# A change to a kernel

A Trainium2 kernel in Tile. Each change is traced through the code before it is run; then its result is given, and at the end why.

## The inputs

From the reference program:

~~~python
D_MODEL = 1024
BATCH = 1
SEQ = 512
DEPTH = 1
GRID_W = 64
CTX_LEN = 256
EPS = 1e-6
N_MOD = 6
SSD_EXPAND = 2
D_SSD = SSD_EXPAND * D_MODEL
SSD_HEADDIM = 64
SSD_HEADS = D_SSD // SSD_HEADDIM
SSD_GROUPS = 4
SSD_HPG = SSD_HEADS // SSD_GROUPS
SSD_STATE = 128
SSD_CONV = 3
SSD_CHUNK = 128
D_BC = SSD_GROUPS * SSD_STATE
D_XBC = D_SSD + 2 * D_BC
DT_MIN = 1e-3
DT_MAX = 1e-1
ATT_HEADS = 16
ATT_KV_HEADS = 4
ATT_GROUP = ATT_HEADS // ATT_KV_HEADS
ATT_HEADDIM = 64
WINDOW = 128
ATT_BLOCK = 128
D_Q = ATT_HEADS * ATT_HEADDIM
D_KV = ATT_KV_HEADS * ATT_HEADDIM
ROPE_BASE = 10000.0
D_FF = 2816
FFN_CONV = 3
N_BRANCH = 2
Z0 = 0
XBC0 = Z0 + D_SSD
DT0 = XBC0 + D_XBC
Q0 = DT0 + 2 * SSD_HEADS
K0 = Q0 + D_Q
V0 = K0 + D_KV
G0 = V0 + D_KV
D_IN = G0 + N_BRANCH * D_MODEL
kernel_name = 'hybrid_ssd_swa_convffn_dit_block'
_drawn_inputs = setup_inputs
def setup_inputs(seed: int = 0) -> dict:
    key = jax.random.key(seed)
    ks = jax.random.split(key, 24)
    f32 = jnp.float32
    def nrm(k, shape, scale):
        return jax.random.normal(k, shape, f32) * scale
    dt0 = jnp.exp(jax.random.uniform(ks[10], (DEPTH, 2, SSD_HEADS), f32,
                                     math.log(DT_MIN), math.log(DT_MAX)))
    return {
        'x': nrm(ks[0], (BATCH, SEQ, D_MODEL), 1.0),
        'c': nrm(ks[1], (BATCH, D_MODEL), 1.0),
        'ctx': nrm(ks[2], (BATCH, CTX_LEN, D_MODEL), 1.0),
        'c_ctx': nrm(ks[3], (D_MODEL,), 1.0),
        'w_mod': nrm(ks[4], (DEPTH, D_MODEL, N_MOD * D_MODEL), 0.5 * D_MODEL ** -0.5),
        'b_mod': nrm(ks[5], (DEPTH, N_MOD * D_MODEL), 0.01),
        'norm1_g': 1.0 + nrm(ks[6], (DEPTH, D_MODEL), 0.05),
        'norm2_g': 1.0 + nrm(ks[7], (DEPTH, D_MODEL), 0.05),
        'w_in': nrm(ks[8], (DEPTH, D_MODEL, D_IN), D_MODEL ** -0.5),
        'ssd_conv_w': nrm(ks[9], (DEPTH, SSD_CONV, D_XBC), SSD_CONV ** -0.5),
        'ssd_conv_b': nrm(ks[11], (DEPTH, D_XBC), 0.01),
        'ssd_dt_bias': dt0 + jnp.log(-jnp.expm1(-dt0)),
        'ssd_a_log': jnp.log(jax.random.uniform(ks[12], (DEPTH, 2, SSD_HEADS), f32, 1.0, 16.0)),
        'ssd_d': 1.0 + nrm(ks[13], (DEPTH, SSD_HEADS), 0.1),
        'ssd_norm_g': 1.0 + nrm(ks[14], (DEPTH, D_SSD), 0.05),
        'w_o_ssd': nrm(ks[15], (DEPTH, D_SSD, D_MODEL), D_SSD ** -0.5),
        'w_o_att': nrm(ks[16], (DEPTH, D_Q, D_MODEL), D_Q ** -0.5),
        'att_sink': nrm(ks[17], (DEPTH, ATT_HEADS), 0.5),
        'w_out': nrm(ks[18], (DEPTH, D_MODEL, D_MODEL), D_MODEL ** -0.5),
        'w_up': nrm(ks[19], (DEPTH, D_MODEL, 2 * D_FF), D_MODEL ** -0.5),
        'ffn_conv_w': nrm(ks[20], (DEPTH, FFN_CONV, 2 * D_FF), FFN_CONV ** -0.5),
        'ffn_conv_b': nrm(ks[21], (DEPTH, 2 * D_FF), 0.01),
        'w_down': nrm(ks[22], (DEPTH, D_FF, D_MODEL), D_FF ** -0.5),
        'final_g': 1.0 + nrm(ks[23], (D_MODEL,), 0.05),
    }
def setup_inputs(seed=0):
    import zlib
    import numpy as np
    out = dict(_drawn_inputs(seed))
    spreads = {}
    factors = {'ctx': 3.87,
     'b_mod': 5.243,
     'norm1_g': 4.355,
     'norm2_g': 3.575,
     'ssd_conv_b': 23.441,
     'ssd_d': 55.552,
     'ssd_norm_g': 6.632,
     'att_sink': 8.0,
     'ffn_conv_b': 8.0}
    for name, (base, spread) in spreads.items():
        noise = np.random.default_rng([zlib.crc32(name.encode()), seed]).standard_normal(out[name].shape)
        drawn = base * np.exp(spread * noise) if base else spread * noise
        out[name] = __import__('jax').numpy.asarray(drawn.astype(out[name].dtype))
    for name, factor in factors.items():
        out[name] = (out[name] * factor).astype(out[name].dtype)
    return out
~~~

## The kernel

This version passes the check below. Parts that the changes do not touch are left out, as marked.

~~~python
from contextlib import ExitStack
import numpy as np
import concourse.bass as bass
import concourse.tile as tile
from concourse import bacc, bass_utils, mybir
from concourse._compat import with_exitstack
F32 = mybir.dt.float32
F32R = mybir.dt.float32r
U8 = mybir.dt.uint8
AF = mybir.ActivationFunctionType
ALU = mybir.AluOpType
AX = mybir.AxisListType
PSUM = bass.MemoryType.PSUM
DRAM = bass.MemoryType.DRAM
P = 128
D = 1024
L = 512
LC = 256
KT = D // P
EPS = 1e-6
NFF = 22
# ... lines 22 to 25 left out
V_FG = 64
# ... lines 27 to 32 left out
def raw(ap):
    return ap.bitcast(F32)
@with_exitstack
def tile_hybrid_layer(
    ctx: ExitStack,
    tc: tile.TileContext,
    xT: bass.AP,
    ctxT: bass.AP,
    cc: bass.AP,
    vecs: bass.AP,
    dta: bass.AP,
    bc: bass.AP,
    wm1: bass.AP,
    wm2: bass.AP,
    w0: bass.AP,
    wk: bass.AP,
    wv: bass.AP,
    wq: bass.AP,
    wx: bass.AP,
    wz: bass.AP,
    wg: bass.AP,
    woa: bass.AP,
    wos: bass.AP,
    wout: bass.AP,
    wup: bass.AP,
    wdn: bass.AP,
    ident_d: bass.AP,
    cos_d: bass.AP,
# ... lines 61 to 66 stand in the diff
    nc = tc.nc
    V, S, G, T = nc.vector, nc.scalar, nc.gpsimd, nc.tensor
    cpool = ctx.enter_context(tc.tile_pool(name="cpool", bufs=1))
    wpool = ctx.enter_context(tc.tile_pool(name="wpool", bufs=2))
    hpool = ctx.enter_context(tc.tile_pool(name="hpool", bufs=1))
    tpool = ctx.enter_context(tc.tile_pool(name="tpool", bufs=2))
    dpool = ctx.enter_context(tc.tile_pool(name="dpool", bufs=1, space=DRAM))
    banks_ = {}
    def psum_pools(**sizes):
        if banks_:
            banks_["s"].close()
# ... lines 78 to 87 stand in the diff
        if dbg is not None and name in dbg:
            nc.sync.dma_start(dbg[name], ap)
    def accb():
        return bank("acc")
    def misb():
        return bank("mis")
    TMP = {"ta": 3, "tb": 2, "tc": 2, "te": 2, "tm": 1}
    def tmp(tag):
        return tpool.tile([P, 512], F32, tag=tag, name=tag, bufs=TMP[tag])
    src = {}
    for i, n in enumerate((3, 3, 2)):
        src["v", i] = wv[i, :, : n * 320], n * 320
    for i in range(2):
        src["k", i] = wk[i], 1024
    for i in range(8):
        src["q", i] = wq[i], 1024
        src["oa", i] = woa[i], 1024
# ... lines 105 to 112 stand in the diff
        src["z", i] = wz[i], 1024
        src["g", i] = wg[i], 1024
    for i in range(24):
# ... lines 116 to 121 stand in the diff
        nc.sync.dma_start(r[:, :n], a)
        return r, n
    def split(r, n, hi, lo):
        S.copy(hi[:, :n], r[:, :n])
        V.tensor_tensor(lo[:, :n], r[:, :n], raw(hi[:, :n]), ALU.subtract)
    ELSEWHERE = {}
    def load(key):
        r, n = load_raw(key)
        if key[0] == "m":
            return r
        if key in ELSEWHERE:
            hi, lo = ELSEWHERE[key]()
            split(r, n, hi, lo)
            return hi, lo
        hi = wpool.tile([P, 1024], F32R, tag="whi", name="whi", bufs=2)
        lo = wpool.tile([P, 1024], F32R, tag="wlo", name="wlo", bufs=2)
        split(r, n, hi, lo)
        return hi, lo
    def run(prog, early=None):
        seq = [k for keys, _ in prog for k in keys]
        have, nload, nuse = {}, 0, 0
        for keys, fn in prog:
# ... lines 144 to 155 left out
    def gemm(targets, w, nk=KT, m=P, k0=0, first=True, last=True, ks=None):
        hi, lo = w
        for k in range(nk) if ks is None else ks:
            wh, wl = hi[:, k * m : (k + 1) * m], lo[:, k * m : (k + 1) * m]
            a, b = first and k == 0, last and k == nk - 1
            for ps, xh, xl in targets:
                T.matmul(ps, wh, xh[:, k0 + k, :], start=a, stop=False)
                T.matmul(ps, wh, xl[:, k0 + k, :], start=False, stop=False)
            for ps, xh, xl in targets:
                T.matmul(ps, wl, xh[:, k0 + k, :], start=False, stop=b)
            if BETWEEN and k % 3 == 1:
                BETWEEN.pop(0)()
    ident = cpool.tile([P, P], F32, name="ident")
    vec = cpool.tile([P, NV], F32, name="vec")
    ccs = cpool.tile([P, KT, 2], F32, name="ccs")
    bcs = cpool.tile([P, 48], F32, name="bcs")
    nsink = cpool.tile([P, 16], F32, name="nsink")
    dtv = cpool.tile([P, 2], F32, name="dtv")
    sel = cpool.tile([P, P], U8, name="sel")
    ones = cpool.tile([P, P], F32, name="ones")
    rmsc = cpool.tile([P, 2], F32, name="rmsc")
    phalf = cpool.tile([P, 4], F32, name="phalf")
    csil = cpool.tile([P, KT, 2], F32, name="csil")
    half = cpool.tile([P, NV - V_CW], F32, name="half")
    a1 = cpool.tile([P, KT, 2], F32, name="a1")
    s1 = cpool.tile([P, KT, 2], F32, name="s1")
    bp1 = cpool.tile([P, KT], F32, name="bp1")
    mod2 = cpool.tile([P, 32], F32, name="mod2")
    ta_d = dpool.tile([8, P, L], F32, name="ta_d")
    ts_d = dpool.tile([8, P, L], F32, name="ts_d")
    zs_d = dpool.tile([16, P, L], F32, name="zs_d")
    ao_d = dpool.tile([8, P, L], F32, name="ao_d")
    yz_d = dpool.tile([16, P, L], F32, name="yz_d")
# ... lines 189 to 194 stand in the diff
        return half[:, base - V_CW + i : base - V_CW + i + 1]
    def rms_sums(ps, part, nblk, c, first, last, late=False):
        for i in range(nblk):
            m = T.matmul(
                ps[:, i : i + 1], part[:, i * P : (i + 1) * P], rmsc[:, c : c + 1],
                start=first and i == 0, stop=last, skip_group_check=True,
            )
            if i == 0 and late:
                tc.keep_in_program_order(m)
    def rms_root(ps, nblk, eps):
        rs = cpool.tile([P, 4], F32, tag="rs", name="rs", bufs=2)
        ms = cpool.tile([P, 4], F32, tag="ms", name="ms", bufs=2)
        V.tensor_scalar_add(ms[:, :nblk], ps[:, :nblk], eps)
        G.tensor_tensor(rs[:, :nblk], ms[:, :nblk], phalf[:, :nblk], ALU.pow)
        return rs
    def rms_spread(rs, nblk, late=False, new=None):
        pb = (new or misb)()
        for i in range(nblk):
            m = T.transpose(pb[:, i * P : (i + 1) * P], rs[:, i : i + 1].to_broadcast([P, P]), ident)
            if i == 0 and late:
                tc.keep_in_program_order(m)
        return pb
# ... lines 217 to 219 left out
        ps = (new or misb)()
# ... lines 221 to 224 left out
        return rms_spread(rms_sums_of(parts, nblk, c, eps, new), nblk, new=new)
# ... lines 226 to 229 left out
    hlh = hpool.tile([P, KT, L], F32R, tag="hlh", name="hlh")
    hll = hpool.tile([P, KT, L], F32R, tag="hll", name="hll")
# ... lines 232 to 242 left out
    first = {}
    gates = []
    with tc.tile_pool(name="spool", bufs=1) as sp:
# ... lines 246 to 257 left out
            r = sp.tile([P, 640], F32, tag="w0", name="w0", bufs=4)
# ... lines 259 to 279 left out
        S.activation(csil, ccs, AF.Tanh, scale=0.5)
# ... lines 281 to 307 left out
        def split_w(j):
            hi = sp.tile([P, 640], F32R, tag="w0h", name="w0h", bufs=2)
            lo = sp.tile([P, 640], F32R, tag="w0l", name="w0l", bufs=2)
            split(w0_raw[j], 640, hi, lo)
            return hi, lo
        def squares(x_, q, n, ks):
            for k in ks:
                sq = tmp(("ta", "tb")[k % 2])[:, :n] if k else q
# ... lines 316 to 324 left out
        def scaled(j):
# ... lines 326 to 332 left out
        def products(j, w, h, gs=range(NG)):
            st, en = j == 0, j in (NU - 1, KT - 1)
            for a, b in ((0, 0), (0, 1), (1, 0)):
                for i in gs:
                    T.matmul(
                        pg[i], w[a][:, i * P : (i + 1) * P], h[b], start=st and a + b == 0, stop=en and a == 1,
                        skip_group_check=True,
# ... lines 340 to 357 left out
        def spread(x, n):
            r[x] = in_sbuf(rms_spread(r[x], n, new=accb), n, "r_" + x)
# ... lines 360 to 383 left out
        rows = {}
# ... lines 385 to 428 left out
    def z_step(i):
        def fn(w):
            ps = accb()
            gemm([LAT(ps)], w)
            t = tmp("tb")
            S.activation(t, ps, AF.Tanh, scale=0.5)
            o = tmp("te")
            V.scalar_tensor_tensor(o, t, 1.0, ps, ALU.add, ALU.mult)
            nc.sync.dma_start(zs_d[i], o)
        return [("z", i)], fn
    def g_step(i):
        def fn(w):
            ps = accb()
            gemm([LAT(ps)], w)
            t = tmp("tb")
            S.activation(t, ps, AF.Tanh, scale=0.5)
            nc.sync.dma_start((ts_d if i < 8 else ta_d)[i % 8], t)
        return [("g", i)], fn
    macc = {}
    def m_step(i):
        cg, kk = i // 4, i % 4
        def fn(r):
            if kk == 0:
                macc[0] = tmp("tm")
            acc = macc[0]
            for u in range(2):
                k = 2 * kk + u
                sc = csil[:, k, 0:1]
                if k == 0:
# ... lines 458 to 464 stand in the diff
                z = slice(4 * cg, 4 * cg + 4)
                V.tensor_reduce(mod2[:, z], ps.rearrange("p (c q) -> p c q", c=4), axis=AX.X, op=ALU.add)
                V.tensor_tensor(mod2[:, z], mod2[:, z], vec[:, V_BMOD + 16 + 4 * cg : V_BMOD + 20 + 4 * cg], ALU.add)
        return [("m", i)], fn
    a2pool = ExitStack()
    a2p = a2pool.enter_context(tc.tile_pool(name="a2pool", bufs=1, reuse_waits="tile"))
    att_pool = ExitStack()
    attp = att_pool.enter_context(tc.tile_pool(name="attpool", bufs=1, side="right", reuse_waits="tile"))
    att = attp.tile([P, 8, L], F32, name="att")
# ... lines 474 to 478 left out
    def rope_swap(ps, sw, i, scale):
        d, s = ((0, 32), (32, 0), (64, 96), (96, 64))[i]
        S.activation(sw[d : d + 32, :], ps[s : s + 32, :], AF.Copy, scale=scale)
    def rope_cos(ps, scale):
        r = tmp("tb")
        V.scalar_tensor_tensor(r, ps, scale, cosb, ALU.mult, ALU.mult)
# ... lines 485 to 505 left out
    def k_step(t):
        def fn(w):
            pl, pc = accb(), accb()
            gemm([LAT(pl)], w)
            gemm([CTX(pc)], w)
            r, rc = rope(pl, -0.125), tmp("tc")
            S.activation(rc[:, :LC], pc[:, :LC], AF.Copy, scale=-0.125)
            for x, z in ((r, KL), (rc, KC)):
                k_high(x, t, z)
                k_low(x, t, z)
            k_double(t)
        return [("k", t)], fn
    Q, F = {}, {}
# ... lines 519 to 522 left out
    def q_low(r, t):
        q = Q[2 * t], Q[2 * t + 1]
        lo = tmp("tc").bitcast(F32R)
# ... lines 526 to 549 left out
    def q_step(t):
        def fn(w):
            ps = accb()
            gemm([LAT(ps)], w)
            q_split(ps, t)
# ... lines 555 to 558 left out
    psum_pools(acc=(2, 1), score=(1, 2), pt=(3, 1), po=(1, 1))
# ... lines 560 to 566 left out
    NEXT = {"PE": 0.0, "ACT": 0.095, "DVE": 0.083}
    def plan():
        todo = {e: sorted((a for a in ATOMS.values() if a["engine"] == e), key=lambda a: a["rank"]) for e in NEXT}
        left = {e: sum(not a["late"] for a in q) for e, q in todo.items()}
        free, last, order = {"PE": 0.0, "ACT": 1.9, "DVE": 1.0}, dict.fromkeys(NEXT, (0.0, True)), []
# ... lines 572 to 618 left out
    def block_atoms(n, turned):
        j, b = divmod(n, 4)
        k0, k1 = max(b - 1, 0) * P, min(b + 2, 4) * P
# ... lines 622 to 730 left out
    def product_atoms(g, key, accs):
        kind, t = key
# ... lines 733 to 752 left out
        def rope_part(f):
            scale = -0.125 if kind == "k" else 1.0
# ... lines 755 to 784 left out
        last, late = "G%s.7" % G_, g >= OLD
# ... lines 786 to 839 left out
    def tables():
        d, prev = {}, []
        def op(name, engine, cost, fn, needs=None, rank=2e7):
            atom("D" + name, engine, cost, ["D" + n for n in (prev[-1:] if needs is None else needs)], rank, fn, late=True)
            prev.append(name)
        def rows(a, x):
            return 64 * a + 32 * x, 64 * a + 32 * x + 32
        def begin():
# ... lines 848 to 851 left out
            d["tb"] = cpool.tile([P, 256], F32, name="tb")
# ... lines 853 to 929 left out
    def table_turns(d, turned):
# ... lines 931 to 936 left out
        def put(n, o):
# ... lines 938 to 941 left out
            for i, z in enumerate(o()):
                S.copy(z, ps[:, : z.shape[1], i, :] if n == "dt" else ps[:, : z.shape[1], :, i, :])
# ... lines 944 to 946 left out
        ):
            g = len(turned)
            turned.append("D" + n)
            atom("TD" + n, "PE", 0.33, ["D" + x, "l" + turned[g - 3]], -1.0, lambda n=n, m=m: turn(n, m), load=0.055, late=True)
            atom("lD" + n, "ACT", 0.6, ["TD" + n], -1.0, lambda n=n, o=o: put(n, o), late=True)
    def split_atoms():
        def put(k, x):
            if x[k] is None:
                x[k] = attp.tile([P, L], F32R, tag="q", name="q", bufs=7)
            if x is atth:
                S.copy(x[k], att[:, k, :])
            else:
                V.tensor_tensor(x[k], att[:, k, :], raw(atth[k]), ALU.subtract)
        for k in range(8):
            r = 16e3 + k if k > 5 else 12100 + 400 * k
            done = ["f%d" % (4 * (k // 2) + b) for b in range(4)]
            old = ["S%d.3" % (7, 7, 7, 11, 11, 11, 15, 15)[k]]
# ... lines 964 to 969 stand in the diff
    OLD = len(BESIDE)
    BESIDE += [("oa", i) for i in range(2, 6)] + [("z", 14)] + [("oa", i) for i in range(6, 8)]
    RAW = []
    fill = [z_step(i) for i in range(16)] + [g_step(i) for i in range(NG, 16)]
    n2, n3 = 15, 26
    turned, accs = turn_atoms(), []
    for n in range(16):
        block_atoms(n, turned)
    split_atoms()
    for g, key in enumerate(BESIDE):
        product_atoms(g, key, accs)
# ... lines 981 to 986 stand in the diff
            if not a["late"]:
                a["emit"]()
        a2pool.close()
        apool.close()
        tabp = bpool.enter_context(tc.tile_pool(name="tabp", bufs=1, reuse_waits="tile"))
        TX, TU = (tabp.tile([P, 4, 2, 32], F32, name=n) for n in ("TX", "TU"))
        TD = tabp.tile([P, 6, 2, 32], F32, name="TD")
        TT = tabp.tile([P, 4, 32], F32, name="TT")
        eT = tabp.tile([P, 64, 4], F32, name="eT")
        ep = epool.enter_context(tc.tile_pool(name="epool", bufs=1, reuse_waits="tile"))
# ... lines 997 to 999 left out
    psum_pools(mis=(5, 1), acc=(3, 1))
    epool.close()
    att_pool.close()
    bp = bpool.enter_context(tc.tile_pool(name="bpool", bufs=1, reuse_waits="tile"))
    def conv_half(ps, n, base_w, base_b, i, stride, o):
        S.activation(o[:, :n], ps[:, :n], AF.Identity, scale=hcol(base_w, stride + i), bias=hcol(base_b, i))
        V.scalar_tensor_tensor(o[:, 1:n], ps[:, 0 : n - 1], hcol(base_w, i), o[:, 1:n], ALU.mult, ALU.add)
        V.scalar_tensor_tensor(o[:, 0 : n - 1], ps[:, 1:n], hcol(base_w, 2 * stride + i), o[:, 0 : n - 1], ALU.mult, ALU.add)
    def conv_silu(ps, n, i, o):
        a = tmp("ta")
# ... lines 1010 to 1028 left out
    def proj_steps(g):
# ... lines 1030 to 1051 left out
        def x_fn(ct, w):
# ... lines 1053 to 1057 left out
            for pp, n, dst in ((pl, L, d["xs"]), (pc, LC, d["xsc"])):
                xl = tmp("tc")
# ... lines 1060 to 1074 left out
    def square(late=True):
# ... lines 1076 to 1079 left out
        else:
            tag = "th" if late or len(F["ssq"]) % 4 == 0 else "E"
            sq = bp.tile([P, 512], F32, tag=tag, name="sq", bufs=3 if tag == "E" else 1)
# ... lines 1083 to 1087 left out
    def ssd_steps(g):
# ... lines 1089 to 1105 left out
        def states():
# ... lines 1107 to 1119 left out
            def first():
# ... lines 1121 to 1134 left out
        def chunk_in(c):
# ... lines 1136 to 1146 left out
            tok = slice(c * P, (c + 1) * P)
            T.matmul(cb[:, :P], d["BT"][:, tok], d["CT"][:, tok], start=True, stop=True)
            cbd = bp.tile([P, 1], F32, tag="cbd", name="cbd", bufs=2)
            junk = bp.tile([P, P], F32, tag="junk", name="junk", bufs=1)
# ... lines 1151 to 1156 left out
            for q in range(2):
                E = bp.tile([P, 4, P], F32, tag="E", name="E", bufs=3)
# ... lines 1159 to 1170 left out
        def chunk_out(c):
            xs, y, coef = d["xs"], d["y"], d["coef"]
            tok = slice(c * P, (c + 1) * P)
# ... lines 1174 to 1235 left out
    cp = c1pool.enter_context(tc.tile_pool(name="c1pool", bufs=1, reuse_waits="tile"))
    ldt = [cp.tile([P, L], F32, name="ld%d" % i) for i in range(3)]
    yh, yl = [None] * 4, [None] * 4
# ... lines 1239 to 1242 left out
            t = tmp("ta") if k < 3 else ldt[k % 3] if k % 6 < 3 else cp.tile([P, L], F32, tag="ld", name="ld", bufs=3)
# ... lines 1244 to 1247 left out
    mh = hpool.tile([P, 8, L], F32R, tag="hlh", name="mh")
    ml = hpool.tile([P, 8, L], F32R, tag="hll", name="ml")
# ... lines 1250 to 1258 left out
        V.scalar_tensor_tensor(ts, ts, 1.0, F["rs"], ALU.add, ALU.mult)
# ... lines 1260 to 1270 left out
    def os_first(x):
        def fn(*w):
            if x == 0:
                F["os"] = accb(), accb()
            else:
                rows = [merge_rows(o) for o in range(2)]
            first = [(0, o, range(4)) for o in range(2)] if x else [(0, i % 2, (i // 2,)) for i in range(8)]
            with tc.manual_schedule(engines={mybir.EngineType.PE}):
                for u, o, ks in first + [(1, o, range(4, 8)) for o in range(2)]:
                    u += 2 * x
                    gemm([(F["os"][o], yh[u], yl[u])], w[o], k0=-4 * (u % 2), first=u == 0, last=u == 3, ks=ks)
                    if u == 2 and o:
                        F["rs"] = in_sbuf(rms_spread(F["rm"], 4), 4, "r_s")
            if x == 0:
                F["rm"] = rms_sums_of([ssq], 4, 1, 4.0 * EPS, late=True)
            else:
                for o, r in enumerate(rows):
                    merge(F["os"][o], *r, o)
        return [("os", x), ("os", 2 + x)], fn
    def os_step(o):
        def fn(w0, w1):
            ts, ta, ao = merge_rows(o)
            gates(ts, ta, ao)
            ps = accb()
            for u in range(4):
                gemm([(ps, yh[u], yl[u])], (w0, w1)[u // 2], k0=-4 * (u % 2), first=u == 0, last=u == 3, ks=range(4 * (u % 2), 4 * (u % 2) + 4))
            merge(ps, ts, ta, ao, o)
        return [("os", 2 * o), ("os", 2 * o + 1)], fn
    x1 = [hpool.tile([P, 4, L], F32, tag=t, name="x1") for t in ("hch", "hcl")]
    q2 = hpool.tile([P, L], F32, name="q2")
# ... lines 1301 to 1304 left out
    HL = L // 2
    HALF = [slice(0, HL), slice(HL, L)]
    def add_square(q, x, o):
        if o == 0:
            S.activation(q, x, AF.Square)
        else:
            sq = tmp("tc")
            S.activation(sq, x, AF.Square)
            V.tensor_tensor(q, q, sq, ALU.add)
    def half_gemm(ps, xh, xl, z, w, m, k0, nk, after={}):
        wh, wl = w
        for k in range(m):
            n, c = k0 + k, slice(k * P, (k + 1) * P)
            h, l = xh[:, n, z], xl[:, n, z]
            T.matmul(ps[:, :HL], wh[:, c], h, start=n == 0, stop=False)
            T.matmul(ps[:, :HL], wh[:, c], l, start=False, stop=False)
            T.matmul(ps[:, :HL], wl[:, c], h, start=False, stop=n == nk - 1)
            if n in after:
                after[n]()
    def half_sums(pf, q, u):
        rms_sums(pf[:, 2 * u : 2 * u + 2], q[:, HALF[u]], 2, 0, u == 0, False)
    def half_squares(parts):
        r = []
        for n, x in enumerate(parts):
            r.append(tmp("te" if n > 1 else "tc")[:, :HL])
            S.activation(r[-1], x, AF.Square)
        return r
    def half_root(pf, sqs, u):
        for n, sq in enumerate(sqs):
            rms_sums(pf[:, 2 * u : 2 * u + 2], sq, 2, 0, False, n == len(sqs) - 1)
        return rms_root(pf[:, 2 * u : 2 * u + 2], 2, EPS)
    def piece_in(tag):
        def fn():
            t = cp.tile([P, 2, 1024], F32R, tag=tag, name="wlast")
            return t[:, 0, :], t[:, 1, :]
# ... lines 1340 to 1342 left out
    def out_step(o):
        def fn(w):
            xt = tmp("te")
            nc.sync.dma_start(xt, xT[o // 2, :, (o % 2) * L : (o % 2 + 1) * L])
            ps = accb()
            gemm([(ps, mh, ml)], w)
            if o == 0:
                V.tensor_scalar_mul(g1h, mod2[:, 0:8], 0.5)
            xo = x1[o // 4][:, o % 4, :]
            V.scalar_tensor_tensor(xo, ps, g1h[:, o : o + 1], xt, ALU.mult, ALU.add)
            add_square(q2, xo, o)
        return [("out", o)], fn
    def out_last(*w):
# ... lines 1356 to 1358 left out
        pf = F["pf"] = misb()
        F["r2"] = []
        def root():
            F["rs2"] = half_root(pf, F["sq2"], 0)
        def spread():
            F["r2"].append(rms_spread(F["rs2"], 2))
        with tc.manual_schedule(engines={mybir.EngineType.PE}):
            for u, z in enumerate(HALF):
                for i in range(3):
                    after = {}
                    if u == 1:
                        after = {0: {5: root}, 1: {4: spread}}.get(i, {})
                    if i == 2:
                        after[2] = lambda u=u: half_sums(pf, q2, u)
                    ps = accb()
                    half_gemm(ps, mh, ml, z, w[i], 8, 0, 8, after)
                    x = x1[1][:, 1 + i, z]
                    V.scalar_tensor_tensor(x, ps[:, :HL], g1h[:, 5 + i : 6 + i], xt[i][:, z], ALU.mult, ALU.add)
                F["sq2"] = half_squares([x1[1][:, 1 + i, z] for i in range(3)])
    h2h, h2l = mh, ml
    def norm2_k(k, u):
        a, s, z = a2[:, k : k + 1], mod2[:, 8 + k : 9 + k], HALF[u]
        xr = tmp("tb")[:, :HL]
        V.scalar_tensor_tensor(xr, x1[k // 4][:, k % 4, z], a, F["r2"][u][:, :HL], ALU.mult, ALU.mult)
        S.activation(h2h[:, k, z], xr, AF.Identity, bias=s)
        if k % 2:
            t = tmp("ta")[:, :HL]
            S.activation(t, xr, AF.Identity, bias=s)
# ... lines 1387 to 1397 stand in the diff
        th = tmp("tb")
# ... lines 1399 to 1415 stand in the diff
            pa, pb = accb(), accb()
            if t == 0:
                with tc.manual_schedule(engines={mybir.EngineType.PE}):
                    def product(ps, w, k, u):
                        c, z, st, en = slice(k * P, (k + 1) * P), HALF[u], u == 0 and k == 0, k == KT - 1
                        for v, y in ((0, h2h), (1, h2h), (0, h2l)):
                            T.matmul(
                                ps[:, z], w[v][:, c], y[:, k, z],
                                start=st and v == 0 and y is h2h, stop=en and y is h2l, skip_group_check=True,
                            )
                    for k in range(KT):
                        norm2_k(k, 0)
                        if k == 2:
                            F["rs2"] = half_root(F["pf"], F["sq2"], 1)
                        if k == 5:
                            F["r2"].append(rms_spread(F["rs2"], 2))
                        product(pa, wa, k, 0)
                        product(pb, wb, k, 0)
                    for k in range(KT):
                        norm2_k(k, 1)
                        product(pa, wa, k, 1)
                        product(pb, wb, k, 1)
# ... lines 1438 to 1504 stand in the diff
        + [os_first(0), ([], lambda: y_split(range(12, 16))), os_first(1)]
        + weave([os_step(o) for o in range(2, 8)], msteps[8:18])
        + weave([out_step(o) for o in range(5)], msteps[18:24])
# ... lines 1508 to 1515 stand in the diff
    n = len(cols) // P
    k = w.shape[0] // P
    return np.ascontiguousarray(w[:, cols].reshape(k, P, n, P).transpose(2, 1, 0, 3).reshape(n, P, k * P))
def _per_channel(v):
    return v.reshape(-1, P).T
def pack(
    x, c, ctx, c_ctx, w_mod, b_mod, norm1_g, norm2_g, w_in, ssd_conv_w, ssd_conv_b, ssd_dt_bias, ssd_a_log, ssd_d,
    ssd_norm_g, w_o_ssd, w_o_att, att_sink, w_out, w_up, ffn_conv_w, ffn_conv_b, w_down, final_g,
):
    f = lambda a: np.asarray(a)
    x, c, ctx, c_ctx, w_mod, w_in = f(x), f(c), f(ctx), f(c_ctx), f(w_mod)[0], f(w_in)[0]
    w_o_ssd, w_o_att, w_out, w_up, w_down = f(w_o_ssd)[0], f(w_o_att)[0], f(w_out)[0], f(w_up)[0], f(w_down)[0]
    ca = np.ascontiguousarray
    z0, xbc0, dt0 = 0, 2048, 5120
    q0 = dt0 + 64
    k0, v0, g0 = q0 + 1024, q0 + 1280, q0 + 1536
    half = np.r_[0:16, 32:48, 16:32, 48:64]
    perm = lambda base, heads: np.concatenate([base + 64 * h + half for h in range(heads)])
    A = np.arange
    d = {}
    d["xT"] = ca(x[0].T.reshape(4, 2, P, L).transpose(0, 2, 1, 3).reshape(4, P, 2 * L))
    d["ctxT"] = ca(ctx[0].T.reshape(2, 4, P, LC).transpose(0, 2, 1, 3).reshape(2, P, 4 * LC))
    d["cc"] = ca(np.stack([c[0], c_ctx], 1).reshape(KT, P, 2).transpose(1, 0, 2))
    cw, fw = f(ssd_conv_w)[0], f(ffn_conv_w)[0]
    d["vecs"] = ca(
        np.concatenate(
            [_per_channel(f(a)) for a in (b_mod[0], norm1_g[0], norm2_g[0], final_g, ssd_norm_g[0])]
# ... lines 1543 to 1549 left out
    dta = np.stack([f(ssd_dt_bias)[0].reshape(64), f(ssd_a_log)[0].reshape(64)], 1).reshape(2, 1, 32, 2)
    d["dta"] = ca(np.repeat(dta, 2, axis=1).reshape(P, 2))
    d["bc"] = ca(np.concatenate([f(ssd_d)[0], f(att_sink)[0]]))
    d["wm1"] = ca(w_mod[:, :2048].reshape(2, 4, P, 2, KT, P).transpose(4, 0, 2, 1, 3, 5).reshape(16, P, 1024))
    d["wm2"] = ca(w_mod[:, 2048:].reshape(4, 2, P, 8, 512).transpose(3, 0, 2, 1, 4).reshape(8, 4, P, 1024))
    d["wq"] = _cols(w_in, perm(q0, 16))
    d["wk"] = _cols(w_in, perm(k0, 4))
    vdt = ca(w_in[:, np.r_[v0:g0, dt0:q0]].reshape(KT, P, 320).transpose(1, 0, 2)).reshape(P, KT * 320)
    d["wv"] = ca(np.pad(vdt, ((0, 0), (0, 320))).reshape(P, 3, 960).transpose(1, 0, 2))
    d["w0"] = ca(w_in[:, g0 : g0 + 640].reshape(KT, P, 640))
    d["wx"] = _cols(w_in, A(xbc0, dt0))
    d["wz"] = _cols(w_in, A(z0, xbc0))
    d["wg"] = _cols(w_in, A(g0, g0 + 2048))
    d["woa"] = _cols(w_o_att, A(1024))
# ... lines 1564 to 1570 stand in the diff
    ang = np.concatenate([(t // 64).astype(np.float32)[None] * inv[:, None], (t % 64).astype(np.float32)[None] * inv[:, None]])
    cos, sin = np.cos(ang).astype(np.float32), np.sin(ang).astype(np.float32)
    d["cos_d"] = ca(np.tile(cos, (4, 1)))
    d["sin_d"] = ca(np.tile(np.concatenate([-sin, sin]), (2, 1)))
    qq, kk = np.arange(P)[:, None], np.arange(384)[None]
    win = np.where((kk >= qq) & (kk <= qq + 256), 0.0, -NEG).astype(np.float32)
# ... lines 1577 to 1590 stand in the diff
~~~

## The check

Each version is built for the chip and then run in the instruction-level simulator with its race detector on. The run must end, and the outputs must be finite and agree with the reference within bounds. A version can fail by a data race, a semaphore race, a deadlock, NaN or inf, wrong values, a read of memory that it has not written, or a refusal by the build. The simulator fills memory that was never written with NaN and refuses most reads of bytes that still belong to an earlier tile. Tile gives a tile its slot at its first write; tiles of one tag take their slots in the order in which the code first writes them, while other ready work may be reordered; a deadlock over slots is found when the kernel is built.

## Change 1, to the kernel above

~~~diff
--- before.py
+++ after.py
@@ -61,6 +61,8 @@
     sin_d: bass.AP,
     win_d: bass.AP,
     sel_d: bass.AP,
+    bm: bass.AP,
+    fg: bass.AP,
     out: bass.AP,
     dbg=None,
 ):
@@ -78,10 +80,10 @@
         s = banks_["s"] = ExitStack()
         for name, (n, w) in sizes.items():
             pool = s.enter_context(tc.tile_pool(name="p" + name, bufs=n, space=PSUM, reuse_waits="tile"))
-            banks_[name] = pool, w
+            banks_[name] = pool, w, name
     def bank(name):
-        pool, w = banks_[name]
-        return pool.tile([P, 512 * w], F32, tag=name, name=name)
+        pool, w, tag = banks_[name]
+        return pool.tile([P, 512 * w], F32, tag=tag, name=tag)
     psum_pools(acc=(3, 1), mis=(5, 1))
     ctx.callback(lambda: banks_["s"].close())
     def dump(name, ap):
@@ -105,8 +107,6 @@
         src["out", i] = wout[i], 1024
         for u in range(2):
             src["os", 2 * i + u] = wos[i, :, u * 1024 : (u + 1) * 1024], 1024
-        for u, n in ((0, 8), (1, 8), (2, 6)):
-            src["dn", 3 * i + u] = wdn[i, :, u * 1024 : u * 1024 + n * P], n * P
         for u in range(4):
             src["m", 4 * i + u] = wm2[i, u], 1024
     for i in range(16):
@@ -116,6 +116,7 @@
         src["x", i] = wx[i], 1024
     for i in range(2 * NFF):
         src["up", i] = wup[i], 1024
+    src["dn", 0] = wdn[3, 0], 1024
     def load_raw(key):
         a, n = src[key]
         r = wpool.tile([P, 1024], F32, tag="raw", name="wraw", bufs=3)
@@ -189,6 +190,8 @@
     cs_d = dpool.tile([64, L], F32, name="cs_d")
     dt_d = dpool.tile([64, L + LC], F32, name="dt_d")
     tt_d = dpool.tile([64, 4], F32, name="tt_d")
+    wt_d = dpool.tile([4, 6, P, 1024], F32, name="wt_d")
+    sp_d = dpool.tile([3, 6, P, 2, 2, 256], F32, name="sp_d")
     def col(base, i):
         return vec[:, base + i : base + i + 1]
     def hcol(base, i):
@@ -458,7 +461,11 @@
                     V.tensor_scalar_mul(acc, r[:, 0:512], sc)
                 else:
                     V.scalar_tensor_tensor(acc, r[:, u * 512 : u * 512 + 512], sc, acc, ALU.mult, ALU.add)
-            if kk == 3:
+            if kk == 3 and cg > 5:
+                ps = misb()
+                T.matmul(ps, ones, acc, start=True, stop=True)
+                V.tensor_tensor(F["g2"][cg - 6], ps, F["g2"][cg - 6], ALU.add)
+            elif kk == 3:
                 ps = misb()
                 for c in range(4):
                     T.transpose(ps[:, c * P : (c + 1) * P], acc[:, c * P : (c + 1) * P], ident)
@@ -964,6 +971,16 @@
             atom("ah%d" % k, "ACT", 0.587, done + old + (["al4"] if k == 5 else []), r, lambda k=k: put(k, atth))
             old = ["S15.0"] if k == 5 else []
             atom("al%d" % k, "DVE", 0.687, ["ah%d" % k] + old, r, lambda k=k: put(k, attl))
+    def weight_sums():
+        n = 0
+        for dst, at, add in ((0, 0, False), (1, 3, False), (0, 1, True), (1, 1, True), (2, None, False), (2, 0, True), (3, None, False), (3, 2, True)):
+            for g in range(6):
+                x = wt_d[{2: 1, 3: 2}[dst], g] if at is None else wdn[at, g]
+                if add:
+                    i = nc.gpsimd.dma_start(wt_d[dst, g], x, accum_op=ALU.add)
+                else:
+                    i = nc.gpsimd.dma_start(wt_d[dst, g], x)
+                tc.keep_in_program_order(i)
     NP_ = 7
     BESIDE = [("q", 2), ("q", 3), ("z", 0), ("z", 1), ("k", 1), ("q", 4), ("z", 2), ("z", 3), ("q", 5), ("z", 4)]
     BESIDE += [("q", 6), ("z", 5), ("z", 6), ("q", 7)] + [("z", i) for i in range(7, 14)] + [("oa", 0), ("oa", 1)]
@@ -981,6 +998,7 @@
     table_turns(tables(), turned)
     order = plan()
     RAW.append(load_raw(BESIDE[0]))
+    weight_sums()
     bpool, epool = ExitStack(), ExitStack()
     with tc.manual_schedule(engines={mybir.EngineType.PE, mybir.EngineType.Activation, mybir.EngineType.DVE}):
         for a in order:
@@ -1387,11 +1405,15 @@
             G.tensor_tensor(h2l[:, k, z], t, raw(h2h[:, k, z]), ALU.subtract)
         else:
             V.scalar_tensor_tensor(h2l[:, k, z], xr, s, raw(h2h[:, k, z]), ALU.add, ALU.subtract)
+    NP2 = NFF // 2
     def close_c1():
         c1pool.close()
-        c2pool = ctx.enter_context(tc.tile_pool(name="c2pool", bufs=1, reuse_waits="tile"))
-        F["h"] = c2pool.tile([P, NFF, L], F32R, name="fh")
-        F["l"] = c2pool.tile([P, NFF, L], F32R, name="fl")
+        c2 = F["c2"] = ctx.enter_context(tc.tile_pool(name="c2pool", bufs=1, reuse_waits="tile"))
+        for n in ("xh", "xl", "yh", "yl"):
+            F[n] = c2.tile([P, 2, NP2, HL], F32R, tag=n, name="f" + n)
+        F["g2"] = [hpool.tile([P, L], F32, tag=t, name="g2") for t in ("q2", "rbc4")]
+        for c in range(2):
+            nc.sync.dma_start(F["g2"][c], bm[c].partition_broadcast(P))
     def up_first(pa, pb, t):
         a = tmp("ta")
         conv_half(pa, L, V_FW, V_FB, t, 44, a)
@@ -1399,17 +1421,43 @@
         S.activation(th, a, AF.Tanh)
         V.scalar_tensor_tensor(a, th, 1.0, a, ALU.add, ALU.mult)
         return a
+    def r2_(a):
+        return a.rearrange("p (u n) -> p u n", u=2)
+    def kept(x, h, l, p):
+        S.copy(F[h][:, :, p, :], r2_(x))
+        V.tensor_tensor(F[l][:, :, p, :], r2_(x), raw(F[h][:, :, p, :]), ALU.subtract)
+    def pair_operands(a, b, p):
+        g, j = divmod(p, 2)
+        a11, a21, a12, a22 = a[:, HALF[0]], a[:, HALF[1]], b[:, HALF[0]], b[:, HALF[1]]
+        hi, lo, n = (tpool.tile([P, L], F32R, tag="te", name="te", bufs=TMP["te"]) for _ in range(3))
+        u, v = tmp("tb"), tmp("tc")
+        V.tensor_tensor(u[:, HALF[0]], a11, a21, ALU.subtract)
+        V.tensor_tensor(u[:, HALF[1]], u[:, HALF[0]], a22, ALU.add)
+        V.tensor_tensor(v[:, HALF[0]], a12, u[:, HALF[1]], ALU.subtract)
+        V.tensor_tensor(v[:, HALF[1]], a21, a22, ALU.subtract)
+        kept(u, "xh", "xl", p)
+        kept(v, "yh", "yl", p)
+        S.copy(hi, b)
+        V.tensor_tensor(lo, b, raw(hi), ALU.subtract)
+        for i, x in enumerate((hi, lo)):
+            nc.sync.dma_start(sp_d[1:3, g, :, j, i, :].rearrange("u p n -> p u n"), raw(r2_(x)))
+        S.activation(n[:, HALF[0]], a11, AF.Copy, scale=-1.0)
+        V.scalar_tensor_tensor(n[:, HALF[1]], a11, -1.0, raw(n[:, HALF[0]]), ALU.mult, ALU.subtract)
+        nc.sync.dma_start(sp_d[0, g, :, j, :, :], raw(r2_(n)))
     def up_second(a, pb, t):
         b = tmp("tc")
         i = NFF + t
         S.activation(b, pb, AF.Identity, scale=col(V_FW, 44 + i), bias=col(V_FB, i))
         V.scalar_tensor_tensor(b[:, 1:], pb[:, :-1], col(V_FW, i), b[:, 1:], ALU.mult, ALU.add)
         V.scalar_tensor_tensor(b[:, :-1], pb[:, 1:], col(V_FW, 88 + i), b[:, :-1], ALU.mult, ALU.add)
-        V.tensor_tensor(a, a, b, ALU.mult)
-        S.copy(F["h"][:, t, :], a)
-        V.tensor_tensor(F["l"][:, t, :], a, raw(F["h"][:, t, :]), ALU.subtract)
+        if t % 2 == 0:
+            F["even"] = F["c2"].tile([P, L], F32, tag="even", name="even")
+            V.tensor_tensor(F["even"], a, b, ALU.mult)
+        else:
+            V.tensor_tensor(a, a, b, ALU.mult)
+            pair_operands(F["even"], a, t // 2)
     def far_piece():
-        return tuple(F[n][:, NFF - 2 : NFF, :].rearrange("p a b -> p (a b)") for n in ("h", "l"))
+        return tuple(F["c2"].tile([P, 1024], F32R, tag="ww", name="ww", bufs=2) for _ in range(2))
     ELSEWHERE["up", 1] = far_piece
     def up_step(t):
         def fn(wa, wb):
@@ -1438,67 +1486,138 @@
                 a = up_first(pa, pb, t)
             else:
                 gemm([(pa, h2h, h2l)], wa)
+                if t == NFF - 1:
+                    prepared(1)
                 a = up_first(pa, pb, t)
                 gemm([(pb, h2h, h2l)], wb)
             up_second(a, pb, t)
         return [("up", t), ("up", NFF + t)], fn
-    q3 = hpool.tile([P, L], F32, tag="q2", name="q3")
-    def down_step(o):
-        def fn(*w):
-            ps = accb()
-            for i, n in ((0, 8), (1, 8), (2, 6)):
-                gemm([(ps, F["h"], F["l"])], w[i], nk=n, k0=8 * i, first=i == 0, last=i == 2)
-            xo = x1[o // 4][:, o % 4, :]
-            V.scalar_tensor_tensor(xo, ps, mod2[:, 24 + o : 25 + o], xo, ALU.mult, ALU.add)
-            add_square(q3, xo, o)
-        return [("dn", 3 * o + i) for i in range(3)], fn
-    def down_last(*w):
-        pf = misb()
-        for u in range(2):
-            half_sums(pf, q3, u)
-        scaled, r = {}, {}
-        def finish(u):
-            z = HALF[u]
-            r3 = rms_spread(r["s"], 2)
-            if u:
-                r3s = tmp("tc")[:, :HL]
-                S.copy(r3s, rms_spread(r["s"], 2)[:, :HL])
-            for i, cs in enumerate(((0, 1), (2, 3), (4, 5), (6, 7))):
-                for c in cs:
-                    x = x1[c // 4][:, c % 4, z]
-                    if u and c in scaled:
-                        G.tensor_tensor(x, scaled[c], r3s, ALU.mult)
-                    else:
-                        V.scalar_tensor_tensor(x, x, col(V_FG, c), r3[:, :HL], ALU.mult, ALU.mult)
-                n, c = len(cs), cs[0]
-                (S if i % 2 else nc.sync).dma_start(
-                    out[c * P : (c + n) * P, z].rearrange("(a p) t -> p a t", a=n), x1[c // 4][:, c % 4 : c % 4 + n, z]
-                )
-                if c == 0:
-                    yield
-        def root():
-            r["s"] = half_root(pf, r["sq"], 0)
-        def spread():
-            r["f"] = finish(0)
-            next(r["f"])
-        def add(u):
-            xo = x1[1][:, 3, HALF[u]]
-            V.scalar_tensor_tensor(xo, ps[u][:, :HL], mod2[:, 31:32], xo, ALU.mult, ALU.add)
-            r["sq"] = half_squares([xo])
-        for i, c in enumerate((4, 5)):
-            scaled[c] = tmp("te")[:, :HL]
-            S.activation(scaled[c], x1[1][:, c % 4, HALF[1]], AF.Copy, scale=col(V_FG, c))
-        ps = [accb(), accb()]
+    ORDER = ("p3", "p1", "p7", "p6", "p2", "p5", "p4")
+    WEIGHT = {"p1": wdn[0], "p2": wdn[2], "p3": wdn[3], "p5": wt_d[0], "p7": wt_d[1], "p6": wt_d[2], "p4": wt_d[3]}
+    KEPT = {"p7": ("x", 0), "p6": ("x", 1), "p3": ("y", 0), "p5": ("y", 1)}
+    SENT = {"p1": 0, "p2": 1, "p4": 2}
+    ITEMS = [(n, g) for n in ORDER for g in range(6)]
+    AHEAD = 4
+    READY = {}
+    def pairs(g):
+        return 2 if g < 5 else 1
+    def prepared(i):
+        n, g = ITEMS[i]
+        w = 512 * pairs(g)
+        r = wpool.tile([P, 1024], F32, tag="raw", name="wraw", bufs=3)
+        nc.sync.dma_start(r[:, :w], WEIGHT[n][g, :, :w])
+        if i < 2 or "wa" not in F:
+            hi, lo = (wpool.tile([P, 1024], F32R, tag=t, name=t, bufs=2) for t in ("whi", "wlo"))
+        else:
+            hi, lo = (F[t][:, i % 4, :] for t in ("wa", "wb"))
+        split(r, w, hi, lo)
+        READY[i] = hi, lo
+        operand(i)
+    def operand(i):
+        n, g = ITEMS[i]
+        if n in SENT:
+            x = F["c2"].tile([P, 2, 2, HL], F32R, tag="ww", name="ww", bufs=2)
+            nc.sync.dma_start(raw(x[:, : pairs(g)]), sp_d[SENT[n], g, :, : pairs(g)])
+            READY[i] += (lambda j: (x[:, j, 0, :], x[:, j, 1, :])),
+        else:
+            k, u = KEPT[n]
+            READY[i] += (lambda j: (F[k + "h"][:, u, 2 * g + j, :], F[k + "l"][:, u, 2 * g + j, :])),
+    def down(w0):
+        one_pool()
+        F["wa"], F["wb"] = (hpool.tile([P, 4, 1024], F32R, tag=t, name="dnw") for t in ("hlh", "hll"))
+        READY[0] = w0
+        operand(0)
+        ss3 = bp1.rearrange("p (t c) -> p t c", t=4)
+        def block(i, bank, t, first, last):
+            hi, lo, x = READY[i]
+            n, g = ITEMS[i]
+            for j in range(pairs(g)):
+                h, l = x(j)
+                z, r = slice(512 * j, 512 * j + 512), tok(t)
+                T.matmul(bank[t], h[:, r], hi[:, z], start=first and g == 0 and j == 0, stop=False, skip_group_check=True)
+                T.matmul(bank[t], l[:, r], hi[:, z], start=False, stop=False, skip_group_check=True)
+                T.matmul(bank[t], h[:, r], lo[:, z], start=False, stop=last and g == 5, skip_group_check=True)
+        def product(n, bank, first, last):
+            i0 = 6 * ORDER.index(n)
+            seq = [(g, t) for g in range(6) for t in range(2)]
+            if n == "p4":
+                seq = seq[:6] + [(g, t) for t in range(2) for g in range(3, 6)]
+            for g, t in seq:
+                if t == 0:
+                    for k in range(i0 + g, i0 + g + AHEAD):
+                        if 1 < k < len(ITEMS) and k not in READY:
+                            prepared(k)
+                block(i0 + g, bank, t, first, last)
+        def snap(banks, tag):
+            r = []
+            for t in range(2):
+                s = tmp(tag)
+                S.copy(s, banks[t])
+                r.append(s)
+            return r
+        TB = []
+        def rows(t, c):
+            if len(TB) < 2:
+                TB.append(accb())
+            b = F["tb"] = 1 - F.get("tb", 1)
+            for o in range(4):
+                T.transpose(TB[b][:, o * P : (o + 1) * P], x1[c][:, o, tok(t)], ident)
+            return TB[b]
+        XO = {}
+        def update(t, c, y, x):
+            V.tensor_tensor(y, y, F["g2"][c], ALU.mult)
+            V.tensor_tensor(y, y, x, ALU.add)
+            junk = tmp("tm")
+            S.activation(junk, y, AF.Square, accum_out=ss3[:, t, c : c + 1])
+            XO[t, c] = y
+        def finish(t):
+            rs = cpool.tile([P, 4], F32, tag="rs", name="rs", bufs=2)[:, :1]
+            ms = cpool.tile([P, 4], F32, tag="ms", name="ms", bufs=2)[:, :1]
+            V.tensor_tensor(ms, ss3[:, t, 0:1], ss3[:, t, 1:2], ALU.add)
+            V.tensor_scalar(ms, ms, 1.0 / D, EPS, ALU.mult, ALU.add)
+            G.tensor_tensor(rs, ms, phalf[:, 0:1], ALU.pow)
+            for c in range(2):
+                y, z = XO[t, c], slice(512 * c, 512 * c + 512)
+                V.scalar_tensor_tensor(y, y, rs, F["fg"][:, z], ALU.mult, ALU.mult)
+                (S if c else nc.sync).dma_start(out[tok(t), z], y)
         with tc.manual_schedule(engines={mybir.EngineType.PE}):
-            for u, i in ((0, 0), (1, 0), (0, 1), (0, 2), (1, 1), (1, 2)):
-                half_gemm(ps[u], F["h"], F["l"], HALF[u], w[i], (8, 8, 6)[i], 8 * i, NFF, {11: root, 17: spread} if u else {})
-                if i == 2:
-                    add(u)
-            for _ in r["f"]:
-                pass
-            r["s"] = half_root(pf, r["sq"], 1)
-            for _ in finish(1):
-                pass
+            f_ = [accb(), accb()]
+            product("p3", f_, True, True)
+            f = snap(f_, "ta")
+            m = [accb(), accb()]
+            product("p1", m, True, True)
+            sa = snap(m, "tb")
+            h = [accb(), accb()]
+            product("p7", h, True, True)
+            hs = snap(h, "tc")
+            product("p6", m, False, True)
+            sb = snap(m, "te")
+            F["fg"] = F["c2"].tile([P, 2, NP2, HL], F32, tag="xh", name="fgb").rearrange("p a b c -> p (a b c)")[:, :D]
+            nc.sync.dma_start(F["fg"], fg.partition_broadcast(P))
+            e = [accb(), accb()]
+            product("p2", e, True, True)
+            x = [rows(t, 0) for t in range(2)]
+            for t in range(2):
+                V.tensor_tensor(sa[t], e[t], sa[t], ALU.subtract)
+                update(t, 0, sa[t], x[t])
+            product("p5", m, False, True)
+            for t in range(2):
+                V.tensor_tensor(f[t], m[t], f[t], ALU.add)
+                update(t, 1, f[t], rows(t, 1))
+                V.tensor_tensor(hs[t], m[t], hs[t], ALU.subtract)
+                update(2 + t, 1, hs[t], rows(2 + t, 1))
+                finish(t)
+            x = [rows(2 + t, 0) for t in range(2)]
+            product("p4", h, False, True)
+            for t in range(2):
+                V.tensor_tensor(sb[t], h[t], sb[t], ALU.subtract)
+                update(2 + t, 0, sb[t], x[t])
+                finish(2 + t)
+    def one_pool():
+        psum_pools(acc=(8, 1))
+        banks_["mis"] = banks_["acc"]
+    def tok(t):
+        return slice(t * P, t * P + P)
     run(
         [([], lambda: y_split(range(12)))]
         + fill[n3:]
@@ -1508,8 +1627,7 @@
         + [([], vectors)]
         + [([("out", o) for o in (5, 6, 7)], out_last), ([], close_c1)]
         + weave([up_step(t) for t in range(NFF)], msteps[24:])
-        + [down_step(o) for o in range(7)]
-        + [([("dn", 21 + i) for i in range(3)], down_last)],
+        + [([("dn", 0)], down)],
         early=("g", 15),
     )
 def _cols(w, cols):
@@ -1564,7 +1682,8 @@
     d["wos"] = _cols(w_o_ssd, A(1024))
     d["wout"] = _cols(w_out, A(1024))
     d["wup"] = _cols(w_up, A(2 * NFF * P))
-    d["wdn"] = _cols(w_down, A(1024))
+    wd = np.pad(w_down.reshape(11, 2, P, 2, 512), ((0, 1), (0, 0), (0, 0), (0, 0), (0, 0)))
+    d["wdn"] = ca(wd.reshape(6, 2, 2, P, 2, 512).transpose(2, 4, 0, 3, 1, 5).reshape(4, 6, P, 1024))
     d["ident_d"] = np.eye(P, dtype=np.float32)
     inv = (10000.0 ** (-np.arange(0, 32, 2, dtype=np.float32) / np.float32(32))).astype(np.float32)
     t = np.arange(L)
@@ -1577,14 +1696,16 @@
     zero = np.zeros((P, 256), np.float32)
     d["win_d"] = np.concatenate([zero, win, zero], axis=1)
     d["sel_d"] = (np.arange(P)[:, None] > np.arange(P)[None]).astype(np.float32)
+    d["bm"] = ca(f(b_mod)[0, 5120:6144].reshape(2, 512))
+    d["fg"] = ca(f(final_g))
     return d
 def kernel(**inputs):
     arrays = pack(**inputs)
     nc = bacc.Bacc("TRN2", target_bir_lowering=False, num_devices=1)
     aps = {k: nc.dram_tensor(k, a.shape, mybir.dt.from_np(a.dtype), kind="ExternalInput").ap() for k, a in arrays.items()}
-    out = nc.dram_tensor("out", (D, L), F32, kind="ExternalOutput").ap()
+    out = nc.dram_tensor("out", (L, D), F32, kind="ExternalOutput").ap()
     with tile.TileContext(nc) as tc:
         tile_hybrid_layer(tc, out=out, **aps)
     nc.finalize()
     res = bass_utils.run_bass_kernel_spmd(nc, [arrays], core_ids=[0])
-    return np.ascontiguousarray(res.results[0]["out"].T)[None]
+    return np.ascontiguousarray(res.results[0]["out"])[None]
~~~

### Trace

1. Hunks in order.
 - Signature gains `bm` and `fg`.
 - `banks_` stores a third field, the tag.
 - `src["dn"]` shrinks to one key.
 - DRAM tiles `wt_d` and `sp_d` are added.
 - `m_step` for cg 6, 7 adds a `ones` matmul into `F["g2"]`.
 - `weight_sums` issues accumulating DMAs on gpsimd.
 - `close_c1` allocates `xh, xl, yh, yl` and two `g2` tiles (tags q2, rbc4).
 - `pair_operands` writes operand sums to SBUF and three operands to `sp_d`.
 - `up_second` adds tag `even`; `far_piece` moves to tag `ww`, bufs=2.
 - `prepared(1)` is called in the last up step.
 - The down projection becomes seven products over eight `acc` banks, weights in `wa`/`wb` (4 slots each), DMAed operands in `ww`.
 - `pack` reorders `wdn` and adds `bm`, `fg`; the output becomes (L, D).

2. Bank tuple. `pool, w, tag = banks_[name]` matches the new three-field store. `one_pool` sets `banks_["mis"] = banks_["acc"]`, so a later `misb()` would use tag acc. All printed uses agree.

3. Weight layout. The reshape to (6, 2, 2, P, 2, 512) and transpose (2, 4, 0, 3, 1, 5) gives index 2*parity + column half. So wdn[0..3] = B11, B12, B21, B22. Padding 11 pairs to 12 fills g=5, j=1 with zeros, and `pairs(5)` is 1, so the products never use it.

4. `weight_sums`: wt0 = B11+B12; wt1 = B22+B12; wt2 = wt1+B11; wt3 = wt2+B21. Are the read-modify-writes ordered? The Trainium skill's DMA page says an accumulate needs the earlier DMA's semaphore. Each names the same `wt_d[dst, g]` tile bytes as the earlier one, so the tracked dependency supplies that wait. The source copies `wt_d[1, g]` and `wt_d[2, g]` follow their finished sums by the same tracking. Accumulate from gpsimd is the legal issuer.

5. Algebra. u = (A11-A21, A11-A21+A22); v = (A12-A11+A21-A22, A21-A22); n = -A11 split in two.
 - C11 = p2-p1 = A12·B21 + A11·B11.
 - C12 = p1+p6+p5+p3: B11 gives -A11+(A11-A21+A22)+(A21-A22) = 0, B12 gives A11, B22 gives A12.
 - C22 = p1+p6+p5-p7: B12 gives A21, B22 gives A22.
 - C21 = p7+p4-p1-p6: B11 gives A22+A11-(A11-A21+A22) = A21, B12 and B22 give 0, B21 gives A22.
 All four are right.

6. Gate. `ones` matmul sums acc over partitions into every row, and `g2` starts from `bm` = b_mod[5120:6144], which is w_mod columns 2048+6*512 onward. `close_c1` precedes `msteps[24:]`, the first with cg=6. The `ones` fill and any earlier use of tag rbc4 stand in left-out lines.

7. `pair_operands` asks for three `te` tiles with bufs=2. Does the third block? `hi` is read by the `lo` subtraction and its DMA, both earlier than `n`'s first write and neither needing `n`. It only waits. `b` and `v` fill the two `tc` slots; `even` is read in step t+1 before step t+2 rewrites it.

8. PSUM in `down`: f_, m, h, e take 2+2+2+2 = 8 banks. The two `TB` banks are first written after `snap(f_)` has released f_'s. Products p6, p5, p4 use start=False on banks whose bits p1 or p7 set; only reads intervene, which leave the bits. The accumulation holds.

9. `wa`/`wb` slots. At item i the loop prepares through i+3, which writes slot (i+3)%4 = (i-1)%4. In the ordinary sequence both t blocks of i-1 are emitted already. In p4, i0=36; at g=2 items 38..41 are prepared, in slots 2, 3, 0, 1, and 41 replaces 37, finished at g=1. The weights are safe even with the changed order.

10. `ww` slots are different: `x = F["c2"].tile([P, 2, 2, HL], F32R, tag="ww", name="ww", bufs=2)`. There are two, not four, while `AHEAD = 4`. For p1, first item i0=6: tiles 6, 7 fill both slots; 8 waits for (0,1), the last reader of 6. Block (2,0) is the first to need 8, and follows (0,1). Item 9 waits for (1,1), item 11 waits for (3,1), before (5,0). No cycle. p2 runs the same sequence.

11. p4 changes it: `seq = seq[:6] + [(g, t) for t in range(2) for g in range(3, 6)]`. PE order is (0,0),(0,1),(1,0),(1,1),(2,0),(2,1),(3,0),(4,0),(5,0),(3,1),(4,1),(5,1). `SENT` contains p4, so each of items 36..41 takes a `ww` tile. 36 takes slot A, 37 B, 38 A after (0,1), 39 B after (1,1), 40 A after (2,1). Item 41 needs 39 or 40 released.

12. Who releases 39? Its last reader is block (3,1), and 40's is (4,1). Block (5,0) reads `x` of item 41 and stands before both. Is PE free to take (3,1) first? All products are inside `with tc.manual_schedule(engines={mybir.EngineType.PE})`, so PE keeps the code order. Thus DMA 41 waits for (3,1), (3,1) waits behind (5,0), and (5,0) waits for DMA 41. That is a closed cycle.

13. Can another slot break it? `far_piece` shares the tag but adds no buffer, and bufs=2 appears at both calls. The six tiles are distinct, since `k not in READY` makes one per item. No printed line frees 39 early. The cycle does not depend on DMA timing.

14. Remaining places. `F["fg"]` reuses tag xh after p7 and p6, the only products that read it. `XO` has both columns before each `finish`. `ww` and `even` add 10,240 B to the c2 pool beside an unchanged 90,112 B for the four operand arrays; the total with the other pools cannot be formed from printed lines.

15. Weighing: the arithmetic, banks and weight slots hold. The slot cycle at p4 item 41 is certain on every schedule that keeps PE program order, and it would be found while the build allocates slots, before any run. A space refusal is only possible. The forecast is a deadlock.

Verdict before the run: it deadlocks (chance of passing: 4 in 100).

### Result

The version deadlocked.

~~~text
DeadlockException: Deadlock detected!
Tile ww_11592 (needed by I-11593, InstDMACopy from kernel.py::1520) is waiting for a slot of tag 'ww' (without tag= or offset=, a tile's tag is its name) of pool 'c2pool' (bufs=2); all of that tag's slots are held by ww_11556, ww_11574.
If the tiles on a line above must be live at the same time, raise bufs= for their tag or give some of them another tag.
  line 1707, in kernel: with tile.TileContext(nc) as tc:
~~~

## Trying a fix

Steps 11 and 12 found it: ww_11592 fits item 41, the holders ww_11556 and ww_11574 items 39 and 40, under bufs=2. The repair can limit p4's regrouped tail to two operands; starting it at g=4 does so without the 4,096 B of a third slot.

~~~diff
--- before.py
+++ after.py
@@ -1542,5 +1542,5 @@
             seq = [(g, t) for g in range(6) for t in range(2)]
             if n == "p4":
-                seq = seq[:6] + [(g, t) for t in range(2) for g in range(3, 6)]
+                seq = seq[:8] + [(g, t) for t in range(2) for g in range(4, 6)]
             for g, t in seq:
                 if t == 0:
~~~

Item 41 now waits for (3,1), which precedes (4,0) and (5,0); items 40 and 41 then share the two slots until the end. All twelve blocks remain, the start and stop flags keep their places, and weight slot reuse is unchanged. No space is added. What remains is a fault the build never reached, such as an ordering over `sp_d`, `wt_d` or reused tags, or the values; the printed lines show none. Chance of passing: 88 in 100.

The patched version passed the check.

The run confirms that the shorter tail removes the slot cycle and that no other fault stops the check; the patched version was not run on a chip. The patch cures the fault. It gives up one part of the regrouping: (3,1) now runs before (4,0) and (5,0). Giving `ww` a third slot at both calls is untested, and its space cannot be summed from printed lines.

## Why change 1 failed

The rule comes from the code and the message: a live tile's slot is freed only after its last access, read or write, so no tile may be needed by a block that the fixed engine order puts before the last accesses of all tiles holding its tag's slots. Before the change the down projection read the resident arrays `F["h"]` and `F["l"]`, and no operand took a `ww` slot.

On a chip. The build stops while the instructions are being ordered, so no program exists and nothing reaches a chip.

The trace in hindsight. Steps 11 and 12 decided it, and they hold. Recounted, the slots, banks (8), the 10,240 B and 90,112 B, and the four output sums hold. The result settles that the slot cycle, and not the possible space refusal of step 14, stops this build. Step 6 rested partly on left-out lines for the fill of `ones` and earlier uses of `rbc4`, and step 14 on sums that cannot be formed; the patched version adds no space and passed, so the space doubt did not come true.

To carry over. When a block order is rearranged under a fixed engine order, count for each pool tag the tiles whose last reader now comes after the first reader of a later tile, and compare that count, with the later tile added, with `bufs`, separately from the weight slots.
